# A change to a kernel

A Trainium2 kernel in raw Bass. Each change is traced through the code before it is run; then its result is given, and at the end why.

## The inputs

From the reference program:

~~~python
D_MODEL = 1024
BATCH = 1
SEQ = 256
DEPTH = 2
GDN_HEADS = D_MODEL // 256
GDN_DK = 128
GDN_DV = 128
GDN_CONV = 4
GDN_CHUNK = 64
MOBA_HEADS = D_MODEL // 128
MOBA_DH = 64
MOBA_BLOCK = 256
MOBA_TOPK = 3
MOBA_QCHUNK = 32
ROPE_DIMS = MOBA_DH // 4
ROPE_THETA = 500000.0
GDN_QK_W = GDN_HEADS * GDN_DK
GDN_V_W = GDN_HEADS * GDN_DV
MOBA_W = MOBA_HEADS * MOBA_DH
D_MIX = GDN_V_W + MOBA_W
IN_SPLITS = (GDN_QK_W, GDN_QK_W, GDN_V_W, GDN_HEADS, GDN_HEADS, GDN_V_W, MOBA_W, MOBA_W, MOBA_W)
N_IN = sum(IN_SPLITS)
D_FF = 256 * ((8 * D_MODEL // 3 + 255) // 256)
FFN_CONV = 3
DEEPNORM_ALPHA = (2 * DEPTH) ** 0.25
DEEPNORM_BETA = (8 * DEPTH) ** -0.25
LN_EPS = 1e-5
NORM_EPS = 1e-6
DEPTH_2 = 1
HEAD_DIM = 64
N_DIFF_HEADS = D_MODEL // 2 // (2 * HEAD_DIM)
DIFF_WIDTH = N_DIFF_HEADS * 2 * HEAD_DIM
N_DIL_HEADS = D_MODEL // 2 // HEAD_DIM
DIL_WIDTH = N_DIL_HEADS * HEAD_DIM
MIX_WIDTH = DIFF_WIDTH + DIL_WIDTH
DIL_PATTERNS = ((128, 1), (512, 4), (2048, 16))
def setup_inputs(seed=0):
    out = dict(first_inputs(seed))
    for name, value in second_inputs(seed + 1).items():
        if name != "x":
            out[name + "_2"] = value
    return out
def setup_inputs(seed=0):
    import zlib
    import numpy as np
    out = dict(_drawn_inputs(seed))
    spreads = {}
    factors = {'gdn_norm_g': 5.669,
     'ffn_conv_b': 5.227,
     'norm1_g_2': 2.776,
     'lam_q2_2': 5.885,
     'lam_k2_2': 4.862,
     'subln_g_2': 4.244,
     'norm2_g_2': 3.745,
     'norm_f_g_2': 2.871}
    for name, (base, spread) in spreads.items():
        noise = np.random.default_rng([zlib.crc32(name.encode()), seed]).standard_normal(out[name].shape)
        drawn = base * np.exp(spread * noise) if base else spread * noise
        out[name] = __import__('jax').numpy.asarray(drawn.astype(out[name].dtype))
    for name, factor in factors.items():
        out[name] = (out[name] * factor).astype(out[name].dtype)
    return out
~~~

## The kernel

This version passes the check below. Parts that the changes do not touch are left out, as marked.

~~~python
import numpy as np
from contextlib import ExitStack
import concourse.bass as bass
from concourse import mybir
F32 = mybir.dt.float32
U32 = mybir.dt.uint32
ACT = mybir.ActivationFunctionType
ALU = mybir.AluOpType
AX = mybir.AxisListType
P = 128
S = 256
T = S // P
D = 1024
KT = D // P
DEPTH = 2
H = 4
# ... lines 17 to 34 left out
DENSE = [(0, 0, 0), (0, 2, 1), (2, 0, 4), (2, 2, 5), (3, 0, 0), (3, 2, 1), (4, 0, 0), (4, 2, 1), (5, 0, 0), (5, 2, 1), (6, 0, 0), (6, 2, 1), (7, 0, 0), (7, 1, 1)]
# ... lines 36 to 39 left out
DOWN_TILES = [4, 3, 3, 3, 3, 3, 3]
UNITS = 28
ROW_UNITS = 1 + len(DOWN_TILES)
# ... lines 43 to 50 left out
SECOND_BANKS = (0, 1, 4, 5, 4, 5, 4, 5, 4, 5, 4, 5)
SECOND_FILL = {**{i: range(3 * i, 3 * i + 3) for i in range(8)}, 8: (24,), 9: (25,), 10: (26, 27), 11: (28, 29), 12: (30, 31)}
SECOND_READS = {1: 4, 2: 5, 3: 6, 5: 7, 6: 8, 7: 9, 10: 10, 12: 11}
AHEAD = 3
# ... lines 55 to 61 stand in the diff
    same = (i // CHUNK) == (j // CHUNK)
    neg = lambda ok: np.where(ok, 0.0, NEG)
    token, b = i % CHUNK, np.arange(CHUNK)[None, :]
    parts = {
        "ident": (i == j) * 1.0,
        "ones": np.ones((P, P)),
        "eps": np.broadcast_to(np.array([[LN_EPS, NORM_EPS, SUBLN_EPS, 0.0]]), (P, 4)),
# ... lines 69 to 94 left out
    at, cols = {}, 0
    for name, a in parts.items():
        at[name] = (cols, a.shape[1])
# ... lines 98 to 113 left out
PER = dict(
    x_rows=4, rows_t0=2, x0_transposed=2, x0_copied=2, x1_transposed=4, x1_copied=4, conv_in=64, small_in=80,
# ... lines 116 to 126 left out
def build(nc, a, out, scratch, CAT):
    ctx = ExitStack()
# ... lines 129 to 135 stand in the diff
                sems[name] = ctx.enter_context(nc.semaphore(name))
            return sems[name]
        def at(l, name, k):
            return l * PER[name] + k
# ... lines 140 to 142 left out
            def take(self, *dims):
                n = int(np.prod(dims))
                assert self.at + n <= self.hi, (dims, self.at, n, self.hi)
                v = arena[:, self.at:self.at + n]
                self.at += n
                if len(dims) == 2:
                    v = v.rearrange("p (x y) -> p x y", y=dims[1])
                if len(dims) == 3:
                    v = v.rearrange("p (x y z) -> p x y z", y=dims[1], z=dims[2])
                if len(dims) == 4:
                    v = v.rearrange("p (x y z w) -> p x y z w", y=dims[1], z=dims[2], w=dims[3])
                return v
# ... lines 155 to 159 left out
        ln_eps, norm_eps, subln_eps = (table("eps")[:, i:i + 1] for i in range(3))
# ... lines 161 to 166 left out
        root_table = keep.take(1)
# ... lines 168 to 218 left out
        second_scratch = Region(after_experts_ring, free)
        normed_rows = second_scratch.take(T, D)
# ... lines 221 to 227 stand in the diff
        va, vd = second_attention.take(T, 512), second_attention.take(T, 512)
        scores_2 = second_attention.take(4, 2, S)
# ... lines 230 to 234 left out
        mix_flat = mixT.rearrange("p x y -> p (x y)")
        expert_gate = mix_flat[:, 0:HALF]
        expert_x = xT.rearrange("p x y -> p (x y)")[:, 0:KT * CAP].rearrange("p (k s) -> p k s", s=CAP)
        placing = xT.rearrange("p x y -> p (x y)")[:, 256:512]
        hidden_t = xT.rearrange("p x y -> p (x y)")[:, 512:512 + (HT + 1) * 64].rearrange("p (k s) -> p k s", s=64)
        hidden = xT.rearrange("p x y -> p (x y)")[:, 1280:1280 + 6 * P].rearrange("p (m n) -> p m n", n=P)
        gathered = mix_flat[:, HALF:HALF + 256]
        one_hot = mix_flat[:, HALF + 256:HALF + 512].rearrange("p (t n) -> p t n", n=P)
# ... lines 243 to 251 left out
        sum_sq, inv_rms = second_tiny(T), second_tiny(T)
# ... lines 253 to 263 left out
        def _(sp):
            sp.dma_start(x[:, 0, :], a["x"][0, 0:P, :]).then_inc(sem("x_in0"), 16)
            sp.sem_inc(sem("rows_used"), ROW_UNITS)
            def used(l, u):
# ... lines 268 to 277 left out
                return "rows_used", (l + 1) * ROW_UNITS + (1 if u < U_UP else u - U_DOWN + 2)
            def stream(l, u, halves, before=None):
                name, value = before or (used(l, u - RING) if u >= RING else used(l - 1, UNITS + u - RING))
                sp.wait_ge(sem(name), value)
                for to_, from_ in halves:
                    sp.dma_start(to_, from_).then_inc(sem(f"slot_in{u % RING}"), 16)
# ... lines 284 to 287 left out
            def rows(w, l, k0, n, u):
                v = w[bass.ds(l, 1), k0 * P:(k0 + n) * P, :].rearrange("o (k p) n -> p (o k) n", p=P)
                s = slot(u, 1024)
                h = n // 2
# ... lines 292 to 298 stand in the diff
                    w_ = a["w_in"][bass.ds(l, 1), :, OFF["k"] + 256 * j:OFF["k"] + 256 * j + 256].rearrange("o (k p) n -> p (o k) n", p=P)
                    sp.dma_start(slot(0, 512)[:, :, 256 * j:256 * j + 256], w_).then_inc(sem("first_columns" if j == 0 else "slot_in0"), 16)
                for u, name in enumerate(UNITS_IN):
# ... lines 302 to 304 left out
                    if u == RING - 1:
                        sp.wait_ge(sem("x_rows"), at(l, "x_rows", 2))
                        c = a["gdn_conv_w"][bass.ds(l, 1)].rearrange("o j (t p) -> (o j t) p", p=P)
                        sp.dma_start(conv_rows[0:48, 0, :], c).then_inc(sem("conv_in"), 16)
                        f = a["ffn_conv_w"][bass.ds(l, 1)].rearrange("o j (t p) -> (o j t) p", p=P)
                        sp.dma_start(conv_rows[0:88, 1, :], f[0:88, :]).then_inc(sem("conv_in"), 16)
                        sp.dma_start(conv_rows[0:44, 2, :], f[88:132, :]).then_inc(sem("conv_in"), 8 * 2)
                        sp.dma_start(conv_rows[44:88, 2, :], a["ffn_conv_b"][bass.ds(l, 1)].rearrange("o (t p) -> (o t) p", p=P)).then_inc(sem("conv_in"), 16)
                        for i in range(2):
                            for to_, name_ in ((dt_bias, "gdn_dt_bias"), (a_log, "gdn_a_log")):
                                sp.dma_start(to_[CHUNK * i:CHUNK * i + CHUNK, :], a[name_][bass.ds(l, 1), i, :].broadcast_to([CHUNK, PAIRS])).then_inc(sem("small_in"), 16)
                        sp.dma_start(norm_gain, a["gdn_norm_g"][bass.ds(l, 1), :].rearrange("o p -> p o")).then_inc(sem("small_in"), 16)
                        sp.dma_start(ln_g, bcast(a["ln1_g"], l, D)).then_inc(sem("ln1_in"), 16)
                        sp.dma_start(ln_b, bcast(a["ln1_b"], l, D)).then_inc(sem("ln1_in"), 16)
                for i in range(2):
                    stream(l, U_OUT + i, rows(a["w_out"], l, 4 * i, 4, U_OUT + i))
                for i in range(11):
# ... lines 322 to 326 left out
                    if i == RING - 1:
                        sp.wait_ge(sem("x_rows"), at(l, "x_rows", 4))
                        sp.dma_start(ln_g, bcast(a["ln2_g"], l, D)).then_inc(sem("ln2_in"), 16)
                        sp.dma_start(ln_b, bcast(a["ln2_b"], l, D)).then_inc(sem("ln2_in"), 16)
                k0 = 0
# ... lines 332 to 338 left out
            sp.sem_inc(sem("gate_up_free"), GU_RING)
            sp.sem_inc(sem("down_free"), D_RING)
# ... lines 341 to 351 left out
            sp.wait_ge(sem("projected_2"), 12)
            gate_up(0, 0, 0)
            sp.wait_ge(sem("attended"), at(DEPTH, "attended", 8))
# ... lines 355 to 358 left out
            sp.wait_ge(sem("rows_used"), (DEPTH + 1) * ROW_UNITS + 2)
            gate_up(0, 1, 1)
            gate_up(0, 2, 2)
            def stream_gate_up(e, ks):
                for k in ks:
                    sp.wait_ge(sem("gate_up_free"), e * KT + k + 1)
                    gate_up(e, k, (k + GU_RING - 1) % GU_RING)
            def stream_down(e, ks):
                for k in ks:
                    sp.wait_ge(sem("down_free"), e * DOWNS + k + 1)
                    down(e, k)
            for k in range(GU_RING + 1, KT):
                sp.wait_ge(sem("gate_up_free"), k)
# ... lines 372 to 376 left out
            with sp.Fori(2, NE) as e:
                stream_gate_up(e, range(KT))
                stream_down(e, range(DOWNS))
            for t in range(T):
                sp.wait_ge(sem("final_rows"), t + 1)
                sp.dma_start(out[0, t * P:(t + 1) * P, :], x[:, t, :]).then_inc(sem("stored"), 16)
            sp.wait_ge(sem("stored"), 16 * T)
        @block.gpsimd
        def _(pool):
# ... lines 386 to 389 left out
            pool.wait_ge(sem("slot_in1"), 32)
            pool.dma_start(const[:, 2 * P + 4:NC], a["consts"][:, 2 * P + 4:NC]).then_inc(sem("const_in"), 16)
# ... lines 392 to 407 stand in the diff
                pool.dma_start(bias12[:, h, :], v).then_inc(sem("bias_back"), 16)
            pool.dma_start(subln_gain, a["subln_g_2"].broadcast_to([P, P])).then_inc(sem("second_small_in"), 16)
            for n, name in enumerate(("lam_q1_2", "lam_k1_2", "lam_q2_2", "lam_k2_2")):
# ... lines 411 to 417 stand in the diff
        LAYER_PAIRS = [("causal", n) for n in range(4)]
        SECOND_PAIRS = [("diff", n) for n in range(4)] + [("dil", n) for n in range(4)]
# ... lines 420 to 437 left out
        def _(pe):
            mm, tr = nc.tensor.matmul, nc.tensor.transpose
# ... lines 440 to 444 left out
            def transpose_x(src, t, done):
                for kh in range(2):
                    for k in range(4):
                        last = tr(ps[4 + 2 * t + kh][:, k * P:(k + 1) * P], src[:, t, (4 * kh + k) * P:(4 * kh + k + 1) * P], ident)
                    if t or kh:
                        last.then_inc(sem(done), 1)
            def second_tile(l, n):
                pe.wait_ge(sem("x_rows"), at(l, "x_rows", 2 * n + 2))
                transpose_x(x, 1, "x1_transposed")
                pe.wait_ge(sem("x1_copied"), at(l, "x1_copied", 2 * n + 2))
            def channels(u, j0, bank, t=None, step=1, half=None):
                w = slot(u, 512)
                lo, n = (0, S) if t is None else (t * P, P)
                for j in range(2) if half is None else (half,):
                    c = (j0 + j * step) * P
                    for k in range(KT):
                        last = mm(ps[bank][:, j * S + lo:j * S + lo + n], w[:, k, c:c + P], xT[:, k, lo:lo + n], start=(k == 0), stop=(k == KT - 1))
                return last
            def tokens(u, t, bank, half=None):
                w = slot(u, 512)
# ... lines 465 to 471 stand in the diff
                    w = slot(u0 + u, 1024)
# ... lines 473 to 480 stand in the diff
                    unit_in(l, u0 + u)
                    products(u, done, 0)
                    products(u, done, 1).then_inc(sem("rows_used"), 1)
                    done += tiles[u]
                for t in range(T):
                    k0 = done
# ... lines 487 to 494 stand in the diff
                            last.then_inc(sem("rows_used"), 1)
                    if t == 0:
                        last.then_inc(sem("rows_t0"), 1)
            def attention(l, pairs, at_step={}):
                n = 2 * len(pairs)
                for i in range(n + 4):
                    if i < n:
                        kind, pr = pairs[i // 2]
                        q, k, _, E, PT = attention_operands(kind)
                        banks, before = score_banks(kind, i), i - (2 if kind == "causal" else 1)
# ... lines 505 to 507 left out
                        for m in range(2):
                            last = mm(ps[banks[m]][:, 0:n_], q[64 * m:64 * m + 64, pr, (i % 2) * P:(i % 2 + 1) * P],
# ... lines 510 to 525 left out
                    if i >= 5 and i % 2 == 1:
# ... lines 527 to 533 left out
                        bank = ps[attended_bank(kind, pi)]
                        if kind == "diff":
                            for t in range(T):
                                for kt in range(T):
                                    last = mm(bank[:, t * P:(t + 1) * P], PT[:, pi % 2, kt, t * P:(t + 1) * P],
                                              v[:, kt, pr * P:(pr + 1) * P], start=(kt == 0), stop=(kt == T - 1))
                        else:
                            for m in range(2):
                                for kt in range(T):
                                    q0 = kt * P if kind == "causal" else 0
                                    last = mm(bank[64 * m:64 * m + 64, q0:S], v[:, kt, (2 * pr + m) * DH:(2 * pr + m + 1) * DH],
# ... lines 545 to 547 left out
            def first_tile(rows):
                pe.wait_ge(sem("x_rows"), rows)
                transpose_x(x, 0, "x0_transposed")
# ... lines 551 to 557 stand in the diff
                        if i % 2 == 0:
                            unit_in(l, u)
# ... lines 560 to 563 left out
                    if i >= 12:
                        ks = range(2 * quarter, 2 * quarter + 2)
                        for k in ks:
                            last = mm(ps[bank][:, :], xT[:, k, j0 * P:(j0 + 1) * P], slot(u, 512)[:, k, :], start=(k == 0), stop=(k == KT - 1))
                    else:
                        j, c = quarter // 2, (j0 + quarter // 2) * P
                        ks = range(4 * (quarter % 2), 4 * (quarter % 2) + 4)
                        for k in ks:
                            last = mm(ps[bank][:, j * S:(j + 1) * S], slot(u, 512)[:, k, c:c + P], xT[:, k, :], start=(k == 0), stop=(k == KT - 1))
# ... lines 573 to 580 left out
                def on_half_tiles(name, value):
                    pe.wait_ge(sem(name), value)
                    pe.sem_inc(sem("half_tiles_begun"), 1)
                HALVES = [slice(CHUNK * i, CHUNK * i + CHUNK) for i in range(2)]
                pe.wait_ge(sem("x0_copied"), at(l, "x0_copied", 1))
# ... lines 586 to 625 left out
                mm(ps[3][:, 40:56], ones, g_by_head.rearrange("p x y -> p (x y)"), start=True, stop=True).then_inc(sem("cumulated"), 1)
# ... lines 627 to 736 left out
                def mix_half(n):
                    m, half = n // 2, n % 2
                    t, nh = m // 2, m % 2
# ... lines 740 to 762 left out
                for t in range(T):
                    for k in range(4):
                        if t == 0:
                            pe.wait_ge(sem("attended_read"), at(l, "attended_read", k + 1))
                        for nh in range(2):
                            last = mm(ps[ROWS_BANKS[2 * t + nh]][:, :], mixT[:, 4 + k, t * P:(t + 1) * P], slot(U_OUT + 1, 1024)[:, k, nh * 512:(nh + 1) * 512], start=(k == 0), stop=(k == 3))
                    last.then_inc(sem("rows_used" if t else "rows_t0"), 1)
                first_tile(at(l, "x_rows", 3))
                def up(j, t=None):
                    return channels(U_UP + j // 2, j % 2, UP_BANKS[j % 4], t=t, step=2)
                pe.wait_ge(sem("x0_copied"), at(l, "x0_copied", 2))
# ... lines 774 to 780 left out
                for j in range(AHEAD, FT):
                    if j % 2 == 0:
                        unit_in(l, U_UP + j // 2)
# ... lines 784 to 800 stand in the diff
                channels(n // 2, 2 * (n % 2), SECOND_BANKS[n], t=1).then_inc(sem("projected_2"), 1)
            channels(1, 2, SECOND_BANKS[3]).then_inc(sem("projected_2"), 1)
            def second_piece(p):
                n, quarter = 4 + p // 4, p % 4
                u, i = n // 2, n % 2
                bank = ps[SECOND_BANKS[n]]
                if quarter == 0:
                    if i == 0:
                        unit_in(L, u)
                    pe.wait_ge(sem("projected_2_read"), n - 1)
                if u in (2, 5):
                    for k in range(2 * quarter, 2 * quarter + 2):
                        last = mm(bank[:, :], xT[:, k, i * P:(i + 1) * P], slot(u, 512)[:, k, :], start=(k == 0), stop=(k == KT - 1))
# ... lines 814 to 825 left out
            def diff_mix_half(q):
                m, half = q // 2, q % 2
                t, nh = m // 2, m % 2
# ... lines 829 to 832 left out
                if half == 0 and m >= 2:
                    pe.wait_ge(sem("partial_added"), at(L, "partial_added", m - 1))
# ... lines 835 to 862 left out
            for t in range(T):
                for k in range(4):
                    if t == 0:
                        pe.wait_ge(sem("attended_read"), at(L, "attended_read", k + 1))
# ... lines 867 to 872 left out
                last.then_inc(sem("rows_used" if t else "rows_t0"), 2 if t else 1)
# ... lines 874 to 882 left out
            def rows_gathered(done):
                pe.wait_ge(sem("one_hot"), done)
                for t in range(T):
                    for q in range(4):
                        last = mm(ps[7][32 * q:32 * q + 32, 0:256], one_hot[:, t, 32 * q:32 * q + 32], normed_rows[:, t, 256 * q:256 * q + 256], start=(t == 0), stop=(t == T - 1))
                last.then_inc(sem("rows_gathered"), 1)
                for t in range(T):
                    last = mm(ps[2][:, 400:402], one_hot[:, t, :], chosen_pair[:, t, :], start=(t == 0), stop=(t == T - 1))
# ... lines 891 to 896 left out
            pe.wait_ge(sem("h2_rows"), T)
            rows_gathered(1)
            gathered_transposed(1)
            def expert(e, first=False):
                pe.wait_ge(sem("expert_tokens"), e + 1)
                for k in range(KT):
                    if first and k == EXTRA:
                        s_, weights = EXTRA, gate_up_extra
                        pe.wait_ge(sem(f"gu_in{EXTRA}"), 32)
                    elif first:
# ... lines 907 to 913 left out
                    for b, (c0, n) in enumerate(PIECES):
                        for q in range(4):
                            c = (q % 2) * HALF + c0
                            last = mm(ps[b][32 * q:32 * q + 32, 0:n], expert_x[:, k, :], weights[:, q // 2, c:c + n], start=(k == 0), stop=(k == KT - 1))
# ... lines 918 to 923 left out
                for j in range(DOWNS):
# ... lines 925 to 929 left out
                    for r in range(n):
                        for q in range(4):
                            last = mm(ps[5][32 * q:32 * q + 32, 0:256], hidden_t[:, c0 // P + r, 32 * half:32 * half + 32], down_ring[b][:, r, 256 * q:256 * q + 256],
# ... lines 933 to 937 left out
                        gathered_transposed(e + 2)
# ... lines 939 to 946 stand in the diff
                expert(e)
        @block.scalar
        def _(act):
            f = nc.scalar.activation
            def copy_x1T(l, n):
                act.wait_ge(sem("x1_transposed"), at(l, "x1_transposed", 2 * n + 2))
                f(xT[:, 4:8, P:2 * P], ps[7][:, :].rearrange("p (x y) -> p x y", y=P), ACT.Copy).then_inc(sem("x1_copied"), 1)
            def attention(l, pairs, at_step={}):
                n = 2 * len(pairs)
                for i in range(n + 5):
                    if i < n:
# ... lines 958 to 960 left out
                        for m in range(2):
                            last = f(E[:, i % 4, m, 0:n_], E[:, i % 4, m, 0:n_], ACT.Exp, bias=neg_max[:, i % 4, m:m + 1], accum_out=exp_sum[:, i % 4, m:m + 1])
# ... lines 963 to 965 left out
                    if 2 <= i < n + 2:
# ... lines 967 to 974 left out
                        f(PT[:, b // 2 % 2, 0:w:kts, (b % 2) * P:(b % 2 + 1) * P],
                          ps[transposed_bank(kind, b)][:, 0:w * P].rearrange("p (x y) -> p x y", y=P)[:, ::kts, :], ACT.Copy).then_inc(sem("probs_copied"), 1)
                    if i >= 6 and i % 2 == 0:
                        pi = (i - 6) // 2
                        kind, pr = pairs[pi]
                        if kind != "diff":
# ... lines 981 to 987 stand in the diff
                    act.wait_ge(sem("projected"), at(l, "projected", i + 1))
                    for j in range(2):
                        c = CONV_CHANNELS[i] + j
                        last = f(qkv[:, c, :], ps[DENSE[i][2]][:, j * S:(j + 1) * S], ACT.Copy, scale=conv_w[:, 36 + c:37 + c])
# ... lines 992 to 1001 left out
                def read(i, dst, func=ACT.Copy):
# ... lines 1003 to 1016 left out
                f(logits4, ps[2][:, 0:S], ACT.Copy).then_inc(sem("logits_copied"), 1)
# ... lines 1018 to 1025 left out
                f(log1p_a, exp_neg_abs_a, ACT.Ln, bias=1.0).then_inc(sem("gate_exps"), 1)
# ... lines 1027 to 1029 left out
                f(key_root, key_root, ACT.Exp, scale=-0.5).then_inc(sem("key_roots"), 1)
# ... lines 1031 to 1041 left out
                f(q_squares, qkv[:, 0:4, :], ACT.Square).then_inc(sem("squares"), 1)
                for lv in range(1, 6):
                    for t in range(2):
                        act.wait_ge(sem("x_product"), at(l, "x_product", 2 * lv + t + 1))
                        f(half_product[:, 4 * t:4 * t + 4, :].rearrange("p x y -> p (x y)"), ps[4 + t][:, 0:S], ACT.Copy).then_inc(sem("x_copied"), 1)
# ... lines 1047 to 1089 left out
                def layer_norm_root(n, t):
                    act.wait_ge(sem("norm_stats"), at(l, "norm_stats", 2 * n + t + 1))
                    f(inv_std[:, t, :], mean_var[:, t, 1:2], ACT.Sqrt, bias=ln_eps).then_inc(sem("norm_root"), 1)
                f(root_table, ln_eps, ACT.Sqrt)
# ... lines 1094 to 1096 left out
                for j in range(FT + 1):
                    if j < FT:
# ... lines 1099 to 1101 left out
                        for gv in range(2):
                            c = gv * FT + j
                            last = f(ff_conv[:, j % 3, gv, :], ps[UP_BANKS[j % 4]][:, gv * S:(gv + 1) * S], ACT.Identity,
                                     scale=conv_w[:, 136 + c:137 + c], bias=conv_w[:, 180 + c:181 + c])
                        last.then_inc(sem("up_last_tap"), 1)
                    if j:
                        act.wait_ge(sem("up_convolved"), at(l, "up_convolved", j))
# ... lines 1109 to 1118 stand in the diff
                if n == 0:
                    act.wait_ge(sem("x_rows"), at(L, "x_rows", t + 1))
                elif n == 1:
                    act.wait_ge(sem("second_rows"), t + 1)
                else:
                    act.wait_ge(sem("expert_added"), NE * T - T + t + 1)
                f(normed_rows[:, t, :], x[:, t, :], ACT.Square, accum_out=sum_sq[:, t:t + 1])
                if n == 1:
                    act.wait_ge(sem("h2_transposed"), 2 * t + 1)
                    f(xT[:, 0:4, t * P:(t + 1) * P], ps[H2_BANKS[2 * t]][:, :].rearrange("p (x y) -> p x y", y=P), ACT.Copy).then_inc(sem("h2_copied"), 1)
                act.drain()
                f(inv_rms[:, t:t + 1], sum_sq[:, t:t + 1], ACT.Sqrt, scale=1.0 / D, bias=norm_eps).then_inc(sem("rms_root"), 1 if n else 2)
            rms(0, 1)
            copy_x1T(L, 0)
            def copy_projected(n):
# ... lines 1134 to 1137 left out
                f(d_, ps[SECOND_BANKS[n]][:, :], ACT.Copy).then_inc(sem("projected_2_read"), 1)
# ... lines 1139 to 1142 left out
            def diff_roots():
                act.wait_ge(sem("diff_sums"), 1)
                f(lambda_parts, lambda_parts, ACT.Sqrt, scale=1.0 / P, bias=subln_eps).then_inc(sem("diff_root"), 1)
            def diff_mixed(t):
                act.wait_ge(sem("diff_transposed"), t + 1)
                f(mixT[:, 0:4, t * P:(t + 1) * P], ps[4 + t][:, :].rearrange("p (x y) -> p x y", y=P), ACT.Copy).then_inc(sem("diff_mixed"), 1)
            attention(L, SECOND_PAIRS, {i: lambda n=n: copy_projected(n) for i, n in SECOND_READS.items()}
                      | {13: diff_roots, 15: lambda: diff_mixed(0), 16: lambda: diff_mixed(1)})
            def copy_gathered(done):
                act.wait_ge(sem("rows_gathered"), done)
                f(gathered, ps[7][:, 0:256], ACT.Copy).then_inc(sem("gathered_copied"), 1)
            for t in range(T):
                rms(1, t)
            for t in range(T):
                act.wait_ge(sem("router_bias"), t + 1)
                f(router[:, t, 0:NE], ps[2 + t][:, 0:NE], ACT.Exp, scale=inv_rms[:, t:t + 1], bias=rmax[:, t:t + 1], accum_out=rsum[:, t:t + 1]).then_inc(sem("router_exps"), 1)
            copy_gathered(1)
            with act.Fori(0, NE) as e:
# ... lines 1161 to 1163 left out
                for b, (c0, n) in enumerate(PIECES):
                    act.wait_ge(sem("expert_hidden_transposed"), e * 3 + b + 1)
                    last = f(hidden_t[:, 4 * b:4 * b + 4, :], ps[HID_BANKS[b]][:, 0:S].rearrange("p (x y) -> p x y", y=64), ACT.Copy)
# ... lines 1167 to 1175 stand in the diff
        def _(v):
            w = nc.vector
            def attention(l, pairs, at_step={}):
                n = 2 * len(pairs)
                for i in range(n + 5):
                    if i in at_step:
                        at_step[i]()
                    if i < n:
# ... lines 1184 to 1189 left out
                        for m in range(2):
                            if kind == "causal":
                                bias = table("causal")
                            else:
                                bias = bias12[:, pr if kind == "diff" else H + 2 * pr + m, :]
# ... lines 1195 to 1222 left out
            v.nop().then_inc(sem("x_rows"), 1)
            def copy_x0T(value):
                v.wait_ge(sem("x0_transposed"), value)
                for kh in range(2):
                    last = w.tensor_copy(xT[:, 4 * kh:4 * kh + 4, 0:P], ps[4 + kh][:, :].rearrange("p (x y) -> p x y", y=P))
                last.then_inc(sem("x0_copied"), 1)
# ... lines 1229 to 1231 left out
            def layer_norm(l, n):
                v.wait_ge(sem(("ln1_in", "ln2_in")[n]), l * 32 + 32)
                for t in range(T):
                    if t == 0:
                        v.wait_ge(sem("rows_t0"), at(l, "rows_t0", n + 1))
                    else:
                        v.wait_ge(sem("rows_used"), (l + 1) * ROW_UNITS + (ROW_UNITS if n else 1))
                    for nh in range(2):
                        xs = x[:, t, nh * 512:(nh + 1) * 512]
                        if n == 0:
                            w.tensor_add(xs, xs, ps[ROWS_BANKS[2 * t + nh]][:, :])
                        else:
                            w.scalar_tensor_tensor(xs, xs, ALPHA, ps[ROWS_BANKS[2 * t + nh]][:, :], ALU.mult, ALU.add)
                    v.drain()
                    for nh in range(2):
                        w.bn_stats(stats[:, t, nh, :], x[:, t, nh * 512:(nh + 1) * 512])
# ... lines 1248 to 1251 left out
                    v.drain()
                    v.wait_ge(sem("norm_root"), at(l, "norm_root", 2 * n + t + 1))
# ... lines 1254 to 1273 stand in the diff
                v.drain()
                def taps(i):
                    v.wait_ge(sem("last_tap"), at(l, "last_tap", i + 1))
                    bank = ps[DENSE[i][2]]
                    for s in range(1, TAPS):
                        for j in range(2):
                            c = CONV_CHANNELS[i] + j
                            last = w.scalar_tensor_tensor(qkv[:, c, s:S], bank[:, j * S:(j + 1) * S - s], conv_w[:, 12 * (3 - s) + c:12 * (3 - s) + c + 1],
# ... lines 1282 to 1285 left out
                def per_block(y):
                    return y.unsqueeze(2).broadcast_to([P, BLOCKS, CHUNK])
                def for_blocks(name, n=BLOCKS):
                    return table(name).unsqueeze(1).broadcast_to([P, n, CHUNK])
# ... lines 1290 to 1427 left out
                def partial(m):
                    v.wait_ge(sem("mix_partial"), at(l, "mix_partial", m + 1))
                    xs = x[:, m // 2, (m % 2) * 512:(m % 2 + 1) * 512]
                    w.scalar_tensor_tensor(xs, xs, ALPHA, ps[m % 2][:, :], ALU.mult, ALU.add).then_inc(sem("partial_added"), 1)
# ... lines 1432 to 1452 left out
            def rms(n, t, dst, done):
# ... lines 1454 to 1456 left out
                w.reciprocal(inv_rms[:, t:t + 1], inv_rms[:, t:t + 1])
# ... lines 1458 to 1464 stand in the diff
            w.tensor_mul(router_w, router_w, router_gain.unsqueeze(2).broadcast_to([P, KT, NE]))
# ... lines 1466 to 1482 left out
            def diff_sums():
                squares = qaT.rearrange("p x y -> p (x y)")
                rows = diff_out.rearrange("p x y -> p (x y)")
# ... lines 1486 to 1498 left out
            def diff_partial(m):
                v.wait_ge(sem("mix_partial"), at(L, "mix_partial", m + 1))
                xs = x[:, m // 2, (m % 2) * 512:(m % 2 + 1) * 512]
                w.tensor_add(xs, xs, ps[4 + m % 2][:, :]).then_inc(sem("partial_added"), 1)
# ... lines 1503 to 1505 left out
            def second_rows(t):
                if t == 0:
                    v.wait_ge(sem("rows_t0"), at(L, "rows_t0", 1))
                else:
                    v.wait_ge(sem("rows_used"), (DEPTH + 1) * ROW_UNITS + 2)
                for nh in range(2):
                    xs = x[:, t, nh * 512:(nh + 1) * 512]
# ... lines 1513 to 1517 left out
            def router_bias(t):
# ... lines 1519 to 1521 left out
                w.tensor_mul(rmax[:, t:t + 1], rmax[:, t:t + 1], inv_rms[:, t:t + 1]).then_inc(sem("router_bias"), 1)
# ... lines 1523 to 1563 left out
            def placing_ready():
                v.drain()
# ... lines 1566 to 1577 stand in the diff
                        m = 2 if odd == 0 or b < 2 else 1
                        if b < 2:
                            blocks = lambda y: y.rearrange("p (s n r) -> p r s n", n=P, r=2)[:, odd, :, :]
                        else:
                            blocks = lambda y: y.rearrange("p (n r) -> p r n", r=3)[:, odd::2, :]
                        last = w.tensor_mul(hidden[64 * odd:64 * odd + 64, 2 * b:2 * b + m, :], blocks(expert_gate[0:64, c0:c0 + n]), blocks(ps[b][64:P, 0:n]))
# ... lines 1584 to 1599 stand in the diff
                rms(2, t, x, "final_rows")
_INS = ["x", "w_in", "gdn_conv_w", "gdn_a_log", "gdn_dt_bias", "gdn_norm_g", "w_out", "ln1_g", "ln1_b", "w_up",
        "ffn_conv_w", "ffn_conv_b", "w_down", "ln2_g", "ln2_b", "norm1_g_2", "w_in_2", "lam_q1_2", "lam_k1_2",
# ... lines 1603 to 1623 left out
~~~

## The check

Each version is built for the chip and then run in the instruction-level simulator with its race detector on. The run must end, and the outputs must be finite and agree with the reference within bounds. A version can fail by a data race, a semaphore race, a deadlock, NaN or inf, wrong values, a read of memory that it has not written, or a refusal by the build. The simulator fills memory that was never written with NaN and refuses most reads of bytes that still belong to an earlier tile. The race detector takes semaphore waits and drains, with what follows from them, as order. Queue order serves between TensorE's matmuls and transposes, except in the row-tile case below; on another engine it does not order a compute instruction's write after an earlier compute instruction's read, whatever the distance. It also counts as data races, when nothing orders them, two engines on one PSUM bank and 32-partition quadrant, reads included; two matmuls from different row tiles of one tiling mode into one bank and quadrant; and two Pool instructions in which different Q7 cores both read or both write the same 16 partitions, the cores being counted from each operand's start partition. A wait on an engine's compute instruction covers its earlier compute instructions. Most reads of SBUF or PSUM bytes last written under another tensor's name are refused, padding included.

## Change 1, to the kernel above

~~~diff
--- before.py
+++ after.py
@@ -55,7 +55,7 @@
 EXTRA = GU_RING
 ROWS_BANKS = (2, 3, 6, 7)
 H2_BANKS = (0, 1, 4, 5)
-HID_BANKS, OUT_BANKS = (3, 4, 6), (6, 7, 3, 4)
+HID_BANKS, OUT_BANK = (3, 4, 6), 4
 def constants():
     i = np.arange(P)[:, None]
     j = np.arange(P)[None, :]
@@ -129,7 +129,8 @@
     with ctx:
         free = SBUF_FLOATS
         arena = ctx.enter_context(nc.sbuf_tensor("arena", [P, free], F32))
-        ps = [ctx.enter_context(nc.psum_tensor(f"bank{i}", [P, 512], F32)) for i in range(8)]
+        banks = ctx.enter_context(nc.psum_tensor("bank", [P, 8 * 512], F32))
+        ps = [banks[:, 512 * i:512 * i + 512] for i in range(8)]
         sems = {}
         def sem(name):
             if name not in sems:
@@ -221,7 +222,7 @@
         gain = second_scratch.take(D)
         c_tiny = second_scratch.take(320)
         bias12_at = second_scratch.at
-        out_quarters = second_scratch.take(D)
+        out_quarters = second_scratch.take(D // 4)
         gate_up_extra = second_scratch.take(2, FF)
         second_attention = Region(after_ring, after_experts_ring)
         qaT, kaT, qdT, kdT = (second_attention.take(4, S) for _ in range(4))
@@ -292,7 +293,7 @@
                 return [(s[:, 0:h], v[:, 0:h]), (s[:, h:n], v[:, h:n])]
             def bcast(w, l, n):
                 return w[bass.ds(l, 1), :].broadcast_to([P, n])
-            with sp.Fori(0, DEPTH) as l:
+            for l in range(DEPTH):
                 name, value = used(l - 1, UNITS - RING)
                 sp.wait_ge(sem(name), value)
                 for j in range(2):
@@ -392,16 +393,15 @@
             pool.wait_ge(sem("bias_copied"), 1)
             pool.wait_ge(sem("key_products"), 2)
             pool.dma_start(scratch.rearrange("h (p n) -> h p n", p=P), distance_bias[0:BIAS_HEADS, :].unsqueeze(1).broadcast_to([BIAS_HEADS, P, 2 * S])).then_inc(sem("bias_out"), 16)
-            with pool.Fori(0, DEPTH) as l:
+            for l in range(DEPTH):
                 pool.wait_ge(sem("q_shuffled"), at(l, "q_shuffled", 1))
                 pool.wait_ge(sem("const_in"), 16)
                 nc.gpsimd.tensor_tensor(q_swapped, q_swapped, table("sin").unsqueeze(1).broadcast_to([P, 4, S]), ALU.mult)
                 nc.gpsimd.tensor_tensor(att_q, att_q, table("cos").unsqueeze(1).broadcast_to([P, 4, S]), ALU.mult)
                 pool.drain()
                 nc.gpsimd.tensor_tensor(att_q, att_q, q_swapped, ALU.add).then_inc(sem("q_rotated"), 1)
-                pool.wait_ge(sem("rows_used"), l * ROW_UNITS + (ROW_UNITS + 1))
-                pool.sem_inc(sem("gain_free"), 1)
-                pool.dma_start(gain, a["norm1_g_2"].broadcast_to([P, D])).then_inc(sem("gain_in1"), 16)
+            pool.wait_ge(sem("rows_used"), DEPTH * ROW_UNITS + 1)
+            pool.dma_start(gain, a["norm1_g_2"].broadcast_to([P, D])).then_inc(sem("gain_in1"), 16)
             pool.wait_ge(sem("bias_out"), 16)
             for h in range(BIAS_HEADS):
                 v = scratch[h:h + 1, P - 1:P - 1 + P * (2 * S - 1)].rearrange("o (p n) -> (o p) n", p=P)[:, 0:3 * P]
@@ -411,7 +411,7 @@
                 pool.dma_start(lambda_vectors[:, n, :], a[name].broadcast_to([P, DH])).then_inc(sem("second_small_in"), 16)
             pool.dma_start(router_w, a["w_router_2"][0].rearrange("(k p) e -> p k e", p=P)).then_inc(sem("second_small_in"), 16)
             pool.dma_start(router_gain, a["norm2_columns"]).then_inc(sem("second_small_in"), 16)
-            pool.wait_ge(sem("h1_rows"), DEPTH + 1)
+            pool.wait_ge(sem("h1_rows"), T)
             pool.dma_start(gain, a["norm2_g_2"].broadcast_to([P, D])).then_inc(sem("gain_in2"), 16)
             pool.wait_ge(sem("h2_rows"), T)
             pool.dma_start(gain, a["norm_f_g_2"].broadcast_to([P, D])).then_inc(sem("gain_in3"), 16)
@@ -465,7 +465,7 @@
                 for k in range(KT) if half is None else range(KT // 2 * half, KT // 2 * (half + 1)):
                     last = mm(ps[bank][:, :], xT[:, k, t * P:(t + 1) * P], w[:, k, :], start=(k == 0), stop=(k == KT - 1))
                 return last
-            def rows_product(l, lhsT, u0, tiles, ready, between=None, k_first=0):
+            def rows_product(l, lhsT, u0, tiles, ready, between, k_between):
                 split = len(tiles) - 2
                 done, K = 0, sum(tiles)
                 def products(u, k0, t):
@@ -473,8 +473,10 @@
                     for kk in range(tiles[u]):
                         if t == 0:
                             ready(k0 + kk)
+                        elif k0 + kk == K - k_between:
+                            between()
                         for nh in range(2):
-                            last = mm(ps[ROWS_BANKS[2 * t + nh]][:, :], lhsT[:, (k0 + kk + k_first) % K, t * P:(t + 1) * P], w[:, kk, nh * 512:(nh + 1) * 512],
+                            last = mm(ps[ROWS_BANKS[2 * t + nh]][:, :], lhsT[:, k0 + kk, t * P:(t + 1) * P], w[:, kk, nh * 512:(nh + 1) * 512],
                                       start=(k0 + kk == 0), stop=(k0 + kk == K - 1))
                     return last
                 for u in range(split):
@@ -487,8 +489,6 @@
                     for u in (split, split + 1):
                         if t == 0:
                             unit_in(l, u0 + u)
-                        elif u == split + 1 and between:
-                            between()
                         last = products(u, k0, t)
                         k0 += tiles[u]
                         if t:
@@ -551,7 +551,7 @@
             first_tile(1)
             pe.wait_ge(sem("bias_in"), 48)
             mm(ps[3][0:BIAS_HEADS, :], bucket_bias[0:BUCKETS + 1, :], bucket_table[0:BUCKETS + 1, :], start=True, stop=True).then_inc(sem("bias_product"), 1)
-            with pe.Fori(0, DEPTH) as l:
+            for l in range(DEPTH):
                 def dense(i, quarter):
                     u, j0, bank = DENSE[i]
                     if quarter == 0:
@@ -784,17 +784,21 @@
                     if j >= 4:
                         pe.wait_ge(sem("up_convolved"), at(l, "up_convolved", j - 3))
                     up(j).then_inc(sem("up_product"), 1)
+                def next_first_tile():
+                    if l < DEPTH - 1:
+                        first_tile(at(l, "x_rows", 5))
+                    else:
+                        pe.wait_ge(sem("h1_rows"), 1)
+                        transpose_x(normed_rows, 0, "x0_transposed")
                 rows_product(l, hidT, U_DOWN, DOWN_TILES, lambda k: pe.wait_ge(sem("hidden_ready"), at(l, "hidden_ready", k + 1)),
-                             lambda: first_tile(at(l, "x_rows", 5)))
+                             next_first_tile, 2 if l < DEPTH - 1 else 1)
             L = DEPTH
-            pe.wait_ge(sem("h1_rows"), DEPTH)
-            transpose_x(normed_rows, 0, "x0_transposed")
-            pe.wait_ge(sem("x0_copied"), at(L, "x0_copied", 2))
+            pe.wait_ge(sem("x0_copied"), at(L, "x0_copied", 1))
             for n in range(AHEAD):
                 if n % 2 == 0:
                     unit_in(L, n // 2)
                 channels(n // 2, 2 * (n % 2), SECOND_BANKS[n], t=0)
-            pe.wait_ge(sem("h1_rows"), DEPTH + 1)
+            pe.wait_ge(sem("h1_rows"), 2)
             transpose_x(normed_rows, 1, "x1_transposed")
             pe.wait_ge(sem("x1_copied"), at(L, "x1_copied", 2))
             for n in range(AHEAD):
@@ -939,8 +943,9 @@
                 pe.wait_ge(sem("placing_ready"), e + 1)
                 pe.wait_ge(sem("expert_out"), 2 * e + 2)
                 for t in range(T):
-                    for nh in range(2):
-                        last = mm(ps[OUT_BANKS[2 * t + nh]][:, :], placing[:, t * P:(t + 1) * P], out_quarters[:, nh * 512:(nh + 1) * 512], start=True, stop=True)
+                    for q in range(4):
+                        rows = slice(32 * q, 32 * q + 32)
+                        last = mm(ps[OUT_BANK + q][:, 256 * t:256 * t + 256], placing[rows, t * P:(t + 1) * P], out_quarters[rows, :], start=True, stop=True)
                     last.then_inc(sem("expert_placed"), 1)
             expert(0, True)
             with pe.Fori(1, NE) as e:
@@ -981,7 +986,7 @@
                             act.wait_ge(sem("attended"), at(l, "attended", pi + 1))
                             f(mixT[:, 4 + pr, :], ps[attended_bank(kind, pi)][:, 0:S], ACT.Copy).then_inc(sem("attended_read"), 1)
             act.dma_start(const[:, 0:2 * P + 4], a["consts"][:, 0:2 * P + 4]).then_inc(sem("ident_in"), 16)
-            with act.Fori(0, DEPTH) as l:
+            for l in range(DEPTH):
                 copy_x1T(l, 0)
                 act.wait_ge(sem("conv_weights"), at(l, "conv_weights", 1))
                 def last_tap(i):
@@ -1109,10 +1114,11 @@
                         f(ff_conv[:, (j - 1) % 3, 0, :], ff_conv[:, (j - 1) % 3, 0, :], ACT.Silu).then_inc(sem("gate_silu"), 1)
                 f(root_table, ln_eps, ACT.Sqrt)
                 layer_norm_root(1, 0)
-                act.wait_ge(sem("x_rows"), at(l, "x_rows", 5))
-                f(mix_flat[:, 0:D], x[:, 0, :], ACT.Square, accum_out=sum_sq[:, 0:1])
-                act.drain()
-                f(inv_rms[:, 0:1], sum_sq[:, 0:1], ACT.Sqrt, scale=1.0 / D, bias=norm_eps).then_inc(sem("first_rms_root"), 1)
+                if l == DEPTH - 1:
+                    act.wait_ge(sem("x_rows"), at(l, "x_rows", 5))
+                    f(mix_flat[:, 0:D], x[:, 0, :], ACT.Square, accum_out=sum_sq[:, 0:1])
+                    act.drain()
+                    f(inv_rms[:, 0:1], sum_sq[:, 0:1], ACT.Sqrt, scale=1.0 / D, bias=norm_eps).then_inc(sem("first_rms_root"), 1)
                 layer_norm_root(1, 1)
             L = DEPTH
             def rms(n, t):
@@ -1167,9 +1173,8 @@
                     last.then_inc(sem("expert_hidden_copied"), 1)
                 copy_gathered(e + 2)
                 act.wait_ge(sem("down_free"), e * DOWNS + DOWNS + D_RING)
-                for q in range(2):
-                    last = f(out_quarters[32 * q:32 * q + 32, 256 * q:256 * q + 256], ps[5][32 * q:32 * q + 32, 0:256], ACT.Copy)
-                last.then_inc(sem("expert_out"), 1)
+                f(out_quarters[0:64, :], ps[5][0:64, 0:256], ACT.Copy).then_inc(sem("expert_out"), 1)
+            f(root_table, ln_eps, ACT.Sqrt)
             for t in range(T):
                 rms(2, t)
         @block.vector
@@ -1254,20 +1259,20 @@
                     w.reciprocal(inv_std[:, t, :], inv_std[:, t, :])
                     v.drain()
                     w.scalar_tensor_tensor(x[:, t, :], x[:, t, :], inv_std[:, t, :], ln_b, ALU.mult, ALU.add).then_inc(sem("x_rows"), 1)
-                    if t == 0:
-                        copy_x0T(at(l, "x0_transposed", n + 2))
-                    if t == 0 and n == 1:
-                        v.wait_ge(sem("gain_in1"), l * 16 + 16)
-                        v.wait_ge(sem("first_rms_root"), l + 1)
+                    if t == 0 and n == 1 and l == DEPTH - 1:
+                        v.wait_ge(sem("gain_in1"), 16)
+                        v.wait_ge(sem("first_rms_root"), 1)
                         w.reciprocal(inv_rms[:, 0:1], inv_rms[:, 0:1])
                         v.drain()
                         w.scalar_tensor_tensor(normed_rows[:, 0, :], x[:, 0, :], inv_rms[:, 0:1], gain, ALU.mult, ALU.mult).then_inc(sem("h1_rows"), 1)
+                    if t == 0:
+                        copy_x0T(at(l, "x0_transposed", n + 2))
             copy_x0T(1)
             v.wait_ge(sem("x_in1"), 16)
             v.nop().then_inc(sem("x_rows"), 1)
             v.wait_ge(sem("bias_product"), 1)
             w.tensor_copy(distance_bias[0:BIAS_HEADS, :], ps[3][0:BIAS_HEADS, :]).then_inc(sem("bias_copied"), 1)
-            with v.Fori(0, DEPTH) as l:
+            for l in range(DEPTH):
                 copy_x1T(l, 0)
                 v.wait_ge(sem("conv_transposed"), at(l, "conv_transposed", 1))
                 w.tensor_copy(conv_w, ps[2][:, 0:224]).then_inc(sem("conv_weights"), 1)
@@ -1458,7 +1463,6 @@
                 v.drain()
                 w.scalar_tensor_tensor(dst[:, t, :], x[:, t, :], inv_rms[:, t:t + 1], gain, ALU.mult, ALU.mult).then_inc(sem(done), 1)
             L = DEPTH
-            copy_x0T(at(L, "x0_transposed", 2))
             rms(0, 1, normed_rows, "h1_rows")
             copy_x1T(L, 0)
             v.wait_ge(sem("second_small_in"), 112)
@@ -1566,12 +1570,11 @@
                 w.tensor_scalar(placing, table("tok_row"), places[:, 0:1], places[:, 1:2], ALU.is_equal, ALU.mult).then_inc(sem("placing_ready"), 1)
             one_hot_rows(0)
             tokens(1)
-            placing_ready()
             w.memset(hidden[64:P, 5, :], 0.0)
-            w.memset(out_quarters, 0.0)
             v.drain()
             def expert(e):
                 one_hot_rows(e + 1)
+                placing_ready()
                 for b, (c0, n) in enumerate(PIECES):
                     v.wait_ge(sem("expert_silu"), e * 3 + b + 1)
                     for odd in range(2):
@@ -1584,16 +1587,12 @@
                     last.then_inc(sem("expert_hidden"), 1)
                 tokens(e + 2)
                 v.wait_ge(sem("down_free"), e * DOWNS + DOWNS + D_RING)
-                for q in (2, 3):
-                    last = w.tensor_copy(out_quarters[32 * q:32 * q + 32, 256 * q:256 * q + 256], ps[5][32 * q:32 * q + 32, 0:256])
-                last.then_inc(sem("expert_out"), 1)
+                w.tensor_copy(out_quarters[64:P, :], ps[5][64:P, 0:256]).then_inc(sem("expert_out"), 1)
                 for t in range(T):
                     v.wait_ge(sem("expert_placed"), e * T + t + 1)
-                    for nh in range(2):
-                        xs = x[:, t, nh * 512:(nh + 1) * 512]
-                        last = w.tensor_add(xs, xs, ps[OUT_BANKS[2 * t + nh]][:, :])
-                    last.then_inc(sem("expert_added"), 1)
-                placing_ready()
+                    xs = x[:, t, :].rearrange("p (q n) -> p q n", q=4)
+                    w.tensor_add(xs, xs, banks[:, 512 * OUT_BANK:].rearrange("p (q n) -> p q n", q=4)[:, :, 256 * t:256 * t + 256]).then_inc(sem("expert_added"), 1)
+                v.drain()
             with v.Fori(0, NE) as e:
                 expert(e)
             for t in range(T):
~~~

### Trace

1. Hunks in order.
- `OUT_BANKS` (6,7,3,4) becomes `OUT_BANK = 4`.
- Eight PSUM tensors become one `banks` of 8*512 fp32, with `ps[i]` as 512-column slices.
- `out_quarters` shrinks from 1024 to 256 columns.
- `Fori(0, DEPTH)` becomes a Python `range` on all five engines.
- Pool issues the norm1 `gain` load once. `gain_free` increments go. The `h1_rows` waits are renumbered.
- `rows_product` fires `between` at K - k_between and loses `k_first`.
- PE's last-layer `between` transposes `normed_rows`; the separate transpose after the loop goes.
- Expert placement becomes four K=32 products into banks 4 to 7, at columns 256*t.
- ACT computes the first rms root only in the last layer.
- ACT and DVE each copy 64 partitions of `ps[5]`, and a Sqrt table warm-up is added.
- DVE moves `copy_x0T` after the normed row, moves `placing_ready`, drops a memset, and adds from four banks with one instruction.

2. Space and the new tensor. 8 banks of 512 fp32 make 16 KiB per partition, which is exactly PSUM. Each `ps[i]` starts on a 2 KiB boundary, so every matmul output stays in one bank. SBUF use falls by 768 columns.

3. `out_quarters` contents: is any byte read that was never written? ACT writes `out_quarters[0:64, :]` and DVE writes `out_quarters[64:P, :]`, both 256 wide from `ps[5][.., 0:256]`. PE waits for `expert_out` at 2*e+2, and each engine gives one increment per trip. For e=0 the wait is 2, for e=1 it is 4. All 128 partitions by 256 columns are filled, so the removed `memset` is not missed. Row block q holds output columns 256q to 256q+255, as the down product wrote at partitions 32q.

4. Unrolled loops and rows. `rows_used` starts with 8 and gains 8 per layer. Pool's wait of `DEPTH * ROW_UNITS + 1` = 17 is met by 8 + 8 + 1, the out-projection of layer 1. The old trip l=1 waited for 1*8+9 = 17, the same point. In SP, `used(-1, ..)` gives ordinary integers from `(l + 1) * ROW_UNITS + ...`. The closures over `l` are called inside their own trip.

5. `x0_transposed` and `x0_copied`. Before the loop PE gives 1, since only kh=1 increments for t=0. Each layer gives two more, through `first_tile(.. 3)` and `next_first_tile`. The total after two layers is 5. DVE's `copy_x0T(at(l, .., n + 2))` at l=1, n=1 waits for 2+3 = 5. PE then waits for `at(L, "x0_copied", 1)` = 5. The counts agree.

6. Does the new order on DVE deadlock? In layer 1, DVE increments `x_rows` to 9, and ACT waits for `at(1, "x_rows", 5)` = 9 and gives `first_rms_root`. DVE writes `normed_rows[:, 0, :]` and gives `h1_rows` = 1, then waits for the transpose. PE in `next_first_tile` waits for `h1_rows` 1, then transposes. There is no cycle. In layer 0 `first_tile(5)` waits for `x_rows` 5, which DVE gives before `copy_x0T`. The later `h1_rows` waits of 2 fit the single `rms(0, 1, ..)` increment.

7. Position of `between`. The tile list is 4 and six 3s, so K=22. Trigger k=20 in layer 0 and k=21 in layer 1 both lie in the last unit, k 19 to 21, with t=1. The products go to banks 6 and 7, while `transpose_x` for t=0 uses banks 4 and 5. It fires once. What layer buffer lies under `normed_rows`, now written earlier, is in left-out lines, so nothing is concluded there.

8. `placing_ready` now follows `one_hot_rows(e + 1)` and precedes `tokens(e + 2)`. Formerly the placing of expert e was built after `tokens(e + 1)`, and still is. Whether `one_hot_rows` alters `places` is left out. The WAR on `placing` closes through DVE's wait for `expert_placed` at e*2+2 in the previous trip.

9. Placement operands: `placing[rows, ..]` and `out_quarters[rows, :]` both start at 32q with 32 partitions, so each q is a row tile. Do different row tiles meet in one bank? q=0 goes to bank 4, q=1 to 5, q=2 to 6, q=3 to 7, at both t. Each bank sees one row tile, so that rule holds. `start=True` for t=1 clears the bits but not the data of columns 0:256, as the Trainium skill's PSUM page states, so t=0 values survive.

10. Earlier users of the four banks. Bank 5 was read by ACT and DVE before `expert_out`. Banks 4 and 6 were read by ACT's hidden copies, and bank 7 by `copy_gathered(e + 2)`, both ahead of ACT's increment. Placement starts after all of them.

11. Is the evacuation kept apart from the second placement? PE, for t=0, writes `ps[OUT_BANK + q][:, 0:256]` for q=0..3 and attaches `expert_placed` to the last. It goes straight on with t=1, writing columns 256:512 of banks 4 to 7. No wait stands between the two trips. DVE, for e=0 and t=0, waits for `expert_placed` at 1 and then reads `banks[:, 512 * OUT_BANK:]` columns 0:256 in banks 4 to 7, all 128 partitions. That read has no order against PE's four t=1 products in the same banks and quadrants. Disjoint columns do not help: the PSUM page says to guard by bank and quadrant, not by address. The old layout had t=0 in banks 6 and 7 and t=1 in 3 and 4, so its early signal was safe. This one is an unordered conflict in each trip from e=0 onward; for a middle trip, DVE's value 2e+1 likewise comes before the t=1 products.

12. Remaining places. The multi-bank DVE read has one PSUM input and an SBUF second input, which is legal; the advanced-details page says one instruction may read several PSUM banks. The x operand [P, 4, 256] matches the bank view. DVE's `v.drain()` at the trip end orders the adds to `x`. The next trip's bank 5 products depend on DVE's `expert_hidden`, issued after the adds, and a wait covers earlier instructions. No printed wait for `gain_free` remains, though left-out lines could hold one.

13. Weighing. The layer loop counts and the new x0 handshake close on their values. The fault found is PE writing t=1 into banks 4 to 7 while DVE reads t=0 from them, with nothing ordering the pair on any schedule. The unseen overlays could add something but are not needed. The forecast is a data race reported as a PSUM bank conflict in the first expert trip.

Verdict before the run: it fails with a data race (chance of passing: 4 in 100).

### Result

The version failed with a data race.

~~~text
PsumBankConflict: PSUM bank conflict (core 0): DVE READ(bank) and the earlier PE WRITE(bank) both use PSUM bank 4, partitions 0-31, and nothing orders them: the earlier instruction is PE instruction #3164 and engine DVE is only synchronized with PE instructions through #3163.
Prior Instruction I-4331 :  PE Matmult out=[dt.float32@bank_set+2304:[[4096, 128], [1, 256]]] in=[dt.float32@arena_set+45701:[[53200, 32], [1, 256]], dt.float32@arena_set+4750:[[53200, 32], [1, 128]]] start_tensor_calc=True stop_tensor_calc=True tile_size=(32, 128) tile_position=(0, 0) 
Current Instruction I-7093 : DVE TensorTensor wait:S[expert_placed]>=R[DVE_tmp_7090] out=[dt.float32@arena_set+2318:[[53200, 128], [1, 1024]]] in=[dt.float32@arena_set+2318:[[53200, 128], [1, 1024]], dt.float32@bank_set+2048:[[4096, 128], [512, 4], [1, 256]]] op=AluOpType.add  update:S[expert_added]++1
~~~

## Trying a fix

Step 11 found it: PE #3164, tile_position (0, 0), is the first t=1 product into bank 4 (bytes 2304 to 3328 there); DVE's I-7093 is the t=0 add, covered only through #3163. The add must wait for both placements of its trip.

~~~diff
--- before.py
+++ after.py
@@ -1589,6 +1589,6 @@
                 v.wait_ge(sem("down_free"), e * DOWNS + DOWNS + D_RING)
                 w.tensor_copy(out_quarters[64:P, :], ps[5][64:P, 0:256]).then_inc(sem("expert_out"), 1)
+                v.wait_ge(sem("expert_placed"), e * T + T)
                 for t in range(T):
-                    v.wait_ge(sem("expert_placed"), e * T + t + 1)
                     xs = x[:, t, :].rearrange("p (q n) -> p q n", q=4)
                     w.tensor_add(xs, xs, banks[:, 512 * OUT_BANK:].rearrange("p (q n) -> p q n", q=4)[:, :, 256 * t:256 * t + 256]).then_inc(sem("expert_added"), 1)
~~~

The count e * T + T is reached only after the last t=1 product, and PE waits for nothing between its two increments, so no cycle arises. Before the next trip's placement PE waits for DVE's `expert_out`, which follows both adds. `expert_added` keeps its counts. The remaining risk is a later fault in left-out lines, such as other writers of banks 4 to 7 or the values behind `places`, hidden by this first stop. Chance of passing: 85 in 100.

The patched version passed the check.

The run confirms the repair in the simulator; the patched version was not run on a chip. The later wait cures the fault: it gives up only the overlap of the t=0 add with the t=1 placement, which the shared banks forbid. "bytes 2304 to 3328 there" is false: offsets on `bank_set` count fp32 elements, and the write covers 2304 to 2559.

## Why change 1 failed

The Trainium skill's PSUM page has engines kept apart by bank and quadrant, not by address. Before the change, `OUT_BANKS = (6, 7, 3, 4)` gave each t its own banks, and that alone made the early signal safe.

A run on a chip could go wrong too, if the two accesses overlap in time: that page says hardware does not arbitrate, but raises `PSUM_COLLISION`, and colliding reads mostly return wrong data.

The trace in hindsight. The forecast before the run was right, and step 11 decided it: it named the t=1 writes, the t=0 read and the missing wait.

Recounted: K = 4 + 6*3 = 22, the gain wait is 17, and `x0_copied` is 2*2 + 1 = 5. Steps 7, 8 and 12 left doubts on unseen lines: the overlay under `normed_rows`, `one_hot_rows`, and `gain_free`. The patched version keeps those parts, so its pass settles them for the simulator, as it does the handshake of steps 5 and 6 and the row-tile layout of step 9.

To carry over. When a change packs two passes of output into different columns of one PSUM bank, check whether the first pass's completion signal lets another engine read or write that bank and quadrant while TensorE writes the second. The PSUM page's rule goes by bank and quadrant, not by column.
